# A change to a kernel

A Trainium2 kernel in raw Bass. Each change is traced through the code before it is run; then its result is given, and at the end why.

## The inputs

From the reference program:

~~~python
D_MODEL = 1024
BATCH = 1
SEQ = 256
DEPTH = 1
GRID_W = 64
CTX_LEN = 256
D_MIX = D_MODEL
CONV_CH = D_MIX // 2
CONV_WIDTH = 31
N_HEADS = 8
HEAD_DIM = (D_MIX - CONV_CH) // N_HEADS
ATTN_W = N_HEADS * HEAD_DIM
NA_ROWS = 8
NA_COLS = 16
QB_W = 16
KB_W = 32
N_EXPERTS = 16
D_EXPERT = 2048
EC_FACTOR = 2
N_MOD = 6
EPS = 1e-6
NEG_INF = -1e30
W_IN_COLS = 2 * CONV_CH + 3 * ATTN_W
DEPTH_2 = 2
CHUNK = 64
Q_BLOCK = 128
N_A_LAYERS = DEPTH_2 // 2
N_B_LAYERS = DEPTH_2 - N_A_LAYERS
NEG = -1e30
A_HEADS = 16
A_HEAD_DIM = D_MODEL // A_HEADS
IDX_HEADS = 8
IDX_DIM = 64
TOPK_MAX = 256
A_IN_COLS = A_HEADS * A_HEAD_DIM + 2 * A_HEAD_DIM + IDX_HEADS * IDX_DIM + IDX_DIM + IDX_HEADS
N_BUCKETS = 32
MAX_DISTANCE = 128
B_HEADS = 16
QK_NOPE = 64
QK_ROPE = 32
QK_DIM = QK_NOPE + QK_ROPE
V_DIM = 64
KV_LORA = 256
Q_LORA = 384
ROPE_THETA = 10000.0
D_FF = 4 * D_MODEL
_drawn_inputs = setup_inputs
def setup_inputs(seed=0):
    out = dict(first_inputs(seed))
    for name, value in second_inputs(seed + 1).items():
        if name != "x":
            out[name + "_2"] = value
    return out
def setup_inputs(seed=0):
    import zlib
    import numpy as np
    out = dict(_drawn_inputs(seed))
    spreads = {}
    factors = {'norm_mix_g': 3.491,
     'conv_b': 2.843,
     'conv_ln_g': 3.9,
     'conv_ln_b': 3.824,
     'rpb': 5.154,
     'norm_ffn_g': 2.805,
     'a_q_norm_2': 8.0,
     'a_k_norm_2': 8.0,
     'kv_norm_2': 8.0,
     'kv_lora_norm_2': 8.0,
     'k_norm_2': 8.0,
     'b_attn_norm_2': 8.0,
     'b_q_lora_norm_2': 8.0,
     'b_q_norm_2': 8.0}
    for name, (base, spread) in spreads.items():
        noise = np.random.default_rng([zlib.crc32(name.encode()), seed]).standard_normal(out[name].shape)
        drawn = base * np.exp(spread * noise) if base else spread * noise
        out[name] = jnp.asarray(drawn.astype(out[name].dtype))
    for name, factor in factors.items():
        out[name] = (out[name] * factor).astype(out[name].dtype)
    return out
~~~

## The kernel

This version passes the check below. Parts that the changes do not touch are left out, as marked.

~~~python
from contextlib import ExitStack
import numpy as np
import concourse.bass as bass
from concourse import mybir
F32 = mybir.dt.float32
F32R = mybir.dt.float32r
ALU = mybir.AluOpType
ACT = mybir.ActivationFunctionType
AX = mybir.AxisListType.X
P = 128
T = 256
NT = T // P
D = 1024
KD = D // P
# ... lines 15 to 17 left out
GRID_W = 64
# ... lines 19 to 22 left out
NA_ROWS, NA_COLS = 8, 16
HD = 64
RPB_R, RPB_C = 2 * NA_ROWS - 1, 2 * NA_COLS - 1
L_CTX = 256
N_EXP = 16
# ... lines 28 to 30 left out
HEADS = 16
# ... lines 32 to 37 left out
QK_NOPE, QK_ROPE, QK_DIM = 64, 32, 96
KV_LORA, Q_LORA = 256, 384
# ... lines 40 to 48 left out
C_MQ, C_MK, C_ALL = 880, 1136, 1392
V_C, V_CC, V_MIX, V_FFN, V_A, V_KV, V_B, V_MLP = 0, 8, 16, 24, 32, 40, 48, 56
V_CB, V_LG, V_LB, V_KVL, V_QL, V_AQ, V_AK, V_KN, V_QN, V_FIN, V_END = 72, 76, 80, 84, 86, 89, 90, 91, 92, 93, 101
def constants():
# ... lines 53 to 77 left out
    half, exact = N_BUCKETS // 2, N_BUCKETS // 4
# ... lines 79 to 84 left out
class Banks:
    def __init__(self, full, free, chunk_used):
        self.full, self.free, self.chunk_used = full, free, chunk_used
        self.fills, self.signals, self.at, self.last, self.marks = [0] * 8, [0] * 8, {}, 7, {}
# ... lines 89 to 92 left out
        self.last = b
        self.signals[b] += chunk is None
        self.at[name] = (b, self.fills[b], self.signals[b], chunk)
# ... lines 96 to 100 left out
    def filled(self, name):
        b, _, n, chunk = self.at[name]
# ... lines 103 to 105 left out
    def drain_sem(self, name):
        return self.free[self.at[name][0]]
    def wait_free(self, eng, name):
        b, n, _, _ = self.at[name]
# ... lines 110 to 117 left out
        self.eng, self.sem, self.n, self.turn = eng, sem, 0, 0
# ... lines 119 to 126 left out
def two_blocks(nc, I, out, rel_scratch):
    ctx = ExitStack()
    with ctx:
# ... lines 130 to 132 left out
        def sem(name):
            if name not in sems:
                sems[name] = ctx.enter_context(nc.semaphore(name))
            return sems[name]
# ... lines 137 to 156 left out
        bank = [ctx.enter_context(nc.psum_tensor(f"bank{b}", [P, 512], F32)) for b in range(8)]
# ... lines 158 to 199 left out
        G, Gw, gfin = cut(big, 4096, NT, 512), cut(big, 5120, NT, 512), cut(prob, 0, D)
# ... lines 201 to 215 left out
        qT2, qiT = cut(low, 0, KD, T), cut(low, 2048, 4, T)
        kpad, kipad = cut(low, 3072, NT, 3 * HD), cut(low, 3456, NT, 3 * HD)
        kT2, kiT = cut(xnf, 512, 2, T), cut(xnf, 1536, 2, T)
# ... lines 219 to 221 left out
        ckr, dq = cut(xnf, 0, NT, KV_LORA + QK_ROPE), cut(xnf, 576, NT, Q_LORA)
        ckvT, dqT = parts(low_r, 0, 2, T), parts(low_r, 1024, 3, T)
        kv = cut(mid, 0, NT, HEADS, 2 * HD)
        K3, Q3 = cut(big, 0, NT, HEADS, QK_DIM), cut(big, 3072, NT, HEADS, QK_DIM)
        q_squares = [cut(v, 0, NT, HEADS // 2, QK_DIM) for v in (browf, xnf)]
        k_squares = cut(prob, 0, NT, HEADS, QK_NOPE)
        kT3, qT3 = cut(feat, 0, HEADS, T), cut(low, 0, HEADS, T)
        MASKED = QK_DIM + NT
# ... lines 230 to 258 left out
        A_CUTS = [(1024, 1536), (1536, A_COLS), (0, 512), (512, 1024)]
# ... lines 260 to 263 left out
        dkv_c, dq_c = chunk(cols(I["w_dkv_2"], 0, KV_LORA + QK_ROPE)), chunk(cols(I["b_w_dq_2"][0], 0, Q_LORA))
        ukv_c = chunk(cols(I["w_ukv_2"], 0, HEADS * 2 * HD))
        uq_c = [chunk(cols(I["b_w_uq_2"][0], 768 * n, 768 * (n + 1))) for n in range(2)]
# ... lines 267 to 328 left out
        banks = Banks([sem(f"bank_full{b}") for b in range(8)], [sem(f"bank_free{b}") for b in range(8)], chunk_used)
# ... lines 330 to 349 left out
        N_AT = 16
# ... lines 351 to 393 left out
        def pair_groups(pre, beside={}):
            group(f"{pre}S0", f"{pre}S1")
            for i in range(N_AT + 2):
# ... lines 397 to 400 left out
                if 0 < i <= N_AT:
# ... lines 402 to 412 left out
        group("dq0", "ckvT")
        group("dq1", chunk=dq_c)
        group(*(f"ukv0{n}" for n in range(4)), "dqT0", "dqT1")
        group(*(f"ukv1{n}" for n in range(4)), chunk=ukv_c)
        for n in range(2):
# ... lines 418 to 423 stand in the diff
        banks.mark("mlp1")
        def index_group(g):
            if g < 2:
                return 0, P, range(4 * g, 4 * g + 4)
            return 1, T, range(2 * (g - 2), 2 * (g - 2) + 2)
        def pair_heads(i):
            return slice(2 * (i % 8), 2 * (i % 8) + 2)
        def head_at(i, h):
            return pair_heads(i).start + h
        def pair_rows(j):
            return slice(2 * (j % 4), 2 * (j % 4) + 2), slice(P * (j // 4), P * (j // 4 + 1))
        in_parts = [f"{g}{i}" for g, n in (("hT", 4), ("m0T", 4), ("bT", 4)) for i in range(n)]
        in_parts += ["ckvT", "dqT0", "dqT1"] + [f"m1T{i}" for i in range(4)]
# ... lines 437 to 445 left out
        def drained(name):
            b, n, _, _ = banks.at[name]
            return banks.free[b], n + 1
        def bk(name):
            return bank[banks.bank(name)]
        GATE, UP, MISC, TURN = bank[0], bank[1], bank[2], bank[3]
        SUM = bank[4:8]
# ... lines 453 to 455 left out
        norms = {n: tuple(stat(NT) for _ in range(3)) for n in ("rx", "rc", "r2", "rf", "ra", "rm0", "rb", "rm1", "rkv", "rq", "rkr")}
# ... lines 457 to 469 left out
        def _(sp):
            def stream(n, src, reuse=0, turn=0):
                if last_user(n, slot(n)):
                    sp.wait_ge(chunk_used, last_user(n, slot(n)) + turn)
                sp.dma_start(held_as(n, src), src).then_inc(slot_full[slot(n)], 16)
            sp.dma_start(ident, I["constants"][:, C_ID:C_ID + P]).then_inc(sem("ld_ident"), 16)
            sp.dma_start(x[:, :, :], I["x"][0].rearrange("(t p) d -> p t d", p=P)).then_inc(sem("ld_x"), 16)
# ... lines 477 to 484 left out
            sp.dma_start(ctxt, I["ctx"][0].rearrange("(t p) d -> p t d", p=P)).then_inc(sem("ld_ctx"), 16)
            sp.dma_start(con[:, C_TRI:C_END], I["constants"][:, C_TRI:C_END]).then_inc(sem("ld_con"), 16)
# ... lines 487 to 532 left out
        def _(pool):
            pool.memset(brow[:, 0:2, :], 0.0).then_inc(sem("brow_zero"), 1)
            pool.memset(brow2, 0.0).then_inc(sem("brow_zero"), 1)
            for v, g in ((V_KN, I["k_norm_2"].rearrange("(a d) -> a d", a=1)), (V_QN, I["b_q_norm_2"])):
                pool.dma_start(v_rows[v:v + 1, 0:QK_DIM], g).then_inc(sem("ld_gains"), 16)
                pool.dma_start(v_rows[v:v + 1, QK_DIM:P], g[:, 0:P - QK_DIM]).then_inc(sem("ld_gains"), 16)
            def weights_low(n):
                width = width_of(n)
                pool.wait_ge(sem("w_high"), split_no(n) + 1)
                pool.tensor_tensor(low_part(n, width), loaded(n, width), high(n, width).bitcast(F32), ALU.subtract)\
                    .then_inc(sem("w_low_in"), 1)
            rpb = I["rpb"]
            def bias_rows(t, h0, n, dst):
                for odd in range(2):
                    qr = 2 * t + odd
                    p0 = GRID_W * (1 - odd)
                    src = bass.AP(rpb.tensor, (h0 * RPB_R + NA_ROWS - 1 - qr) * RPB_C + NA_COLS - GRID_W,
                                  [[1, GRID_W], [RPB_R * RPB_C, n], [1, SPAN]])
                    pool.dma_start(dst[p0:p0 + GRID_W, :].rearrange("p (h c) -> p h c", c=SPAN), src).then_inc(sem("ld_bias"), 16)
# ... lines 552 to 564 left out
            pool.dma_start(gfin, gf.to_broadcast([P, D])).then_inc(sem("ld_gfin"), 16)
# ... lines 566 to 579 left out
            def heads_scaled(i):
                at, n = A_CUTS[i][0], NT * HEADS // 2
# ... lines 582 to 595 left out
            def split_both(n):
# ... lines 597 to 599 left out
                pool.wait_ge(chunk_used, last_user(n, high_slot(n)))
                for part in range(8):
                    cs = slice(width * part, width * (part + 1))
                    pool.tensor_copy(high(n, 8 * width)[:, cs], loaded(n, 8 * width)[:, cs]).then_inc(sem("w_high_pool"), 1)
                    pool.wait_ge(sem("w_high_pool"), 8 * wo3.index(n) + part + 1)
# ... lines 605 to 614 stand in the diff
        @block.scalar
        def _(act):
            link = Link(act, sem("act_order"))
            def rows(v, src, r):
                act.dma_start(v_rows[v:v + r, :], src.rearrange("(r c) -> r c", c=P)).then_inc(sem("ld_rows"), 16)
            for v, c in ((V_C, I["c"][0]), (V_CC, I["c_ctx"])):
                act.dma_start(v_rows[v:v + 8, :], c.rearrange("(r c) -> r c", c=P)).then_inc(sem("ld_c"), 16)
            rows(V_MIX, I["norm_mix_g"][0], 8)
            rows(V_FFN, I["norm_ffn_g"][0], 8)
            rows(V_A, I["a_attn_norm_2"][0], 8)
            rows(V_KV, I["kv_norm_2"], 8)
            rows(V_B, I["b_attn_norm_2"][0], 8)
            rows(V_MLP, I["mlp_norm_2"].rearrange("l d -> (l d)"), 16)
            rows(V_FIN, I["norm_final_g"], 8)
            rows(V_CB, I["conv_b"][0], 4)
            rows(V_LG, I["conv_ln_g"][0], 4)
# ... lines 631 to 633 left out
            for v, name in ((V_AQ, "a_q_norm_2"), (V_AK, "a_k_norm_2")):
                for half in range(2):
                    act.dma_start(v_rows[v:v + 1, HD * half:HD * (half + 1)], I[name]).then_inc(sem("ld_rows"), 16)
            act.dma_start(onehot[0:N_BUCKETS, :], I["bucket_rows"]).then_inc(sem("ld_rel"), 16)
            act.dma_start(rel_tab[0:N_BUCKETS, :], I["rel_bias_2"]).then_inc(sem("ld_rel"), 16)
            act.dma_start(cw_rows[0:TAPS, :], I["conv_w"][0]).then_inc(sem("ld_cw"), 16)
# ... lines 640 to 646 left out
            def rms(name, src, junk, width, ready=None, tiles=range(NT)):
                ss, rs, _ = norms[name]
                for t in tiles:
# ... lines 650 to 652 left out
                    act.activation(rs[:, t:t + 1], ss[:, t:t + 1], ACT.Sqrt, bias=eps, scale=1.0 / width)\
                        .then_inc(sem(name + "_root"), 1)
# ... lines 655 to 662 left out
            act.dma_start(rel_scratch, rel_rows[0:HEADS, :]).then_inc(sem("rel_saved"), 16)
            def weights_high(n, b=0, part=0, of=1, gain=None):
# ... lines 665 to 673 left out
                else:
                    for k in range(KD):
                        last = act.activation(split_as(n, KD, width // KD)[0][:, k, :], held_as(n, chunks[n])[:, k, :], ACT.Copy,
                                              scale=vT[:, gain + k:gain + k + 1])
# ... lines 678 to 703 left out
            act.dma_start(wr[:, :, :], I["w_router"][0].rearrange("(k p) e -> p k e", p=P)).then_inc(sem("ld_wr"), 16)
            for dst, src in ((kn_bc, I["k_norm_2"].rearrange("(a d) -> a d", a=1)), (qn_bc, I["b_q_norm_2"])):
                act.dma_start(dst[:, :], src[:, QK_NOPE:].to_broadcast([P, QK_ROPE])).then_inc(sem("ld_kn"), 16)
# ... lines 707 to 713 left out
            for i in range(2):
                act.wait_ge(*banks.filled(f"q{i}"))
                act.activation(qT1[:, 2 * i:2 * i + 2, :].rearrange("p a (t b) -> p (a t) b", t=NT)[:, :, ::-1],
                               bk(f"q{i}")[:, :].rearrange("p (a b) -> p a b", a=4), ACT.Copy, scale=HD ** -0.5).then_inc(banks.drain_sem(f"q{i}"), 1)
            weights_high(proj["v"])
            act.wait_ge(sem("rel_saved"), 16)
            def local_out(dst, name, i):
                act.wait_ge(*banks.filled(f"{name}{i}"))
                act.activation(dst[:, i, :], bk(f"{name}{i}")[:, :], ACT.Copy).then_inc(banks.drain_sem(f"{name}{i}"), 1)
# ... lines 723 to 731 left out
            def attend_local():
# ... lines 733 to 744 left out
                for j in range(N_NA):
                    if j + 1 < N_NA:
                        exps(j + 1)
                    for h in range(2):
                        act.wait_ge(*banks.filled(f"naT{j}{h}"))
                        act.activation(pT[2 * (j % 2) + h], bk(f"naT{j}{h}")[:, :].rearrange("p (a b) -> p a b", a=4),
                                       ACT.Copy).then_inc(banks.drain_sem(f"naT{j}{h}"), 1)
# ... lines 752 to 761 left out
            def attend_pairs(pre, parts_out, between=None, scale=None):
                def exp(i):
                    _, n, heads = tile_step(i)
# ... lines 765 to 770 left out
                def high_out(j):
                    rows, tokens = pair_rows(j)
                    act.wait_ge(*banks.filled(f"{pre}X{j}"))
                    act.activation(parts_out[0][:, rows, tokens],
                                   bk(f"{pre}X{j}")[:, 0:T].rearrange("p (a b) -> p a b", a=2), ACT.Copy).then_inc(sem(pre + "_hi"), 1)
                exp(0)
                for i in range(N_AT):
# ... lines 778 to 781 left out
                    act.activation(pT[i % 4][:, 0:n, :], bk(f"{pre}T{i}")[:, 0:n * P].rearrange("p (a b) -> p a b", a=n),
                                   ACT.Copy).then_inc(banks.drain_sem(f"{pre}T{i}"), 1)
# ... lines 784 to 789 left out
            def parts_high(name, dst, n=4, v=None, pairs=None):
                for i in pairs or range(n):
# ... lines 792 to 795 left out
                    else:
                        for k in (2 * i, 2 * i + 1):
                            last = act.activation(dst[0][:, k, :], bk(f"{name}{i}")[:, (k % 2) * T:(k % 2 + 1) * T], ACT.Copy,
                                                  scale=vT[:, v + k:v + k + 1])
                    last.then_inc(sem("hi_out"), 1)
            def mlp_units(layer):
# ... lines 802 to 822 left out
                for t in range(NT):
                    act.activation(cut(low, 0, NT, D)[:, t, :], x[:, t, :], ACT.Square,
                                   accum_out=norms[f"rm{layer}"][0][:, t:t + 1]).then_inc(sem(f"rm{layer}_ss"), 1)
            warm_root()
            rms("r2", x, xn, D, lambda t: [(sem("x1"), 2 * (t + 1))], [0])
            for i in (1, 3):
                act.wait_ge(*banks.filled(f"x2T{i}"))
                act.activation(xT2[:, 2 * i:2 * i + 2, :], bk(f"x2T{i}")[:, :].rearrange("p (a b) -> p a b", a=2),
                               ACT.Copy).then_inc(banks.drain_sem(f"x2T{i}"), 1)
            rms("r2", x, xn, D, lambda t: [(sem("x1"), 2 * (t + 1))], [1])
            act.wait_ge(sem("lg_max"), 1)
            for t in range(NT):
                last = act.activation(aff[:, t, :], logits[:, t, :], ACT.Exp, bias=lg_m[:, t:t + 1],
                                      accum_out=lg_s[:, t:t + 1])
            last.then_inc(sem("lg_exp"), 1)
# ... lines 838 to 846 stand in the diff
            act.wait_ge(sem("attn_gain"), 1)
            def half_square(t, d):
# ... lines 849 to 858 stand in the diff
            weights_high(pa_c[1])
            for t in range(NT):
                half_square(t, 0)
            weights_high(pa_c[2])
            ss, rs, _ = norms["rf"]
            z_ss, z_root, _ = norms["ra"]
            act.wait_ge(sem("rf_halves"), 2 * NT)
            for t in range(NT):
                act.wait_ge(sem("x_gained"), t + 1)
                last = act.activation(xn[:, t, :], x[:, t, :], ACT.Square, accum_out=z_ss[:, t:t + 1])
            link(last)
            act.wait_ge(sem("ra_eps"), 1)
            for t in range(NT):
                act.activation(z_root[:, t:t + 1], z_ss[:, t:t + 1], ACT.Sqrt, bias=ra_eps[:, t:t + 1], scale=1.0 / D)\
                    .then_inc(sem("ra_root"), 1)
            act.activation(rs, ss, ACT.Sqrt, bias=eps, scale=1.0 / D).then_inc(sem("rf_root"), 1)
            ra = norms["ra"][2]
            act.wait_ge(sem("ra"), 1)
            def project_out(i):
                a, b = A_CUTS[i]
                act.wait_ge(*banks.filled(f"pa{i}1"))
                act.activation(pa[:, 1, a:b], bk(f"pa{i}1")[:, 0:b - a], ACT.Copy, scale=ra[:, 1:2]).then_inc(banks.drain_sem(f"pa{i}1"), 1)
            def head_rms(name, n, scale, count):
                act.wait_ge(sem(name + "_ss"), count)
                act.activation(hs[1][:, 0:n], hs[0][:, 0:n], ACT.Sqrt, bias=eps, scale=scale)\
                    .then_inc(sem(name + "_root"), 1)
            def query_squares(i, tiles=range(NT)):
                at = A_CUTS[i][0]
# ... lines 887 to 891 left out
            def query_root(i):
# ... lines 893 to 895 left out
                act.activation(hs[1][:, cs], hs[0][:, cs], ACT.Sqrt, bias=eps, scale=1.0 / HD).then_inc(sem("q_root"), 1)
# ... lines 897 to 899 left out
            act.activation(mask_r, ident, ACT.Copy, scale=NEG).then_inc(sem("mask_r"), 1)
            weights_high(pa_c[3])
            act.wait_ge(*banks.filled("kiT"))
            act.activation(kiT, bk("kiT")[:, :].rearrange("p (a b) -> p a b", a=2), ACT.Copy).then_inc(banks.drain_sem("kiT"), 1)
# ... lines 904 to 915 left out
            def queries_out(pair):
                for i in pair:
                    act.wait_ge(*banks.filled(f"q2T{i}"))
                    act.activation(qT2[:, 2 * i:2 * i + 2, :], bk(f"q2T{i}")[:, :].rearrange("p (a b) -> p a b", a=2), ACT.Copy,
                                   scale=vT[:, V_AQ:V_AQ + 1]).then_inc(banks.drain_sem(f"q2T{i}"), 1)
# ... lines 921 to 934 left out
            weights_high(dq_c, gain=V_B)
            parts_high("bT", hb)
            rms("rb", x, xn, D, lambda t: [(sem("xm0"), 2 * (t + 1))], [1])
            weights_high(ukv_c)
            def latents_high(name, dst, v, k0, nk):
                act.wait_ge(*banks.filled(name))
                for k in range(nk):
                    last = act.activation(dst[0][:, k0 + k, :], bk(name)[:, k * T:(k + 1) * T], ACT.Copy,
                                          scale=vT[:, v + k0 + k:v + k0 + k + 1])
                last.then_inc(sem("hi_out"), 1)
            rms("rkv", ckr, cut(prob, 0, NT, KV_LORA), KV_LORA, lambda t: [drained(f"ckr{t}")])
            ss_kr = norms["rkr"][0]
            for t in range(NT):
                last = act.activation(cut(prob, 1300, NT, QK_ROPE)[:, t, :], ckr[:, t, KV_LORA:], ACT.Square,
# ... lines 949 to 956 stand in the diff
                for n in range(4):
                    act.wait_ge(*drained(f"ukv{t}{n}"))
                act.activation(k_squares[:, t, :, :], kv[:, t, :, 0:QK_NOPE], ACT.Square).then_inc(sem("k_squares"), 1)
            latents_high("dqT0", dqT, V_QL, 0, 2)
# ... lines 961 to 979 stand in the diff
            query_latents(0, [1])
            query_latents(1, range(NT))
            act.wait_ge(sem("qk_gain"), 1)
            def heads_out(name, dst, v, pairs):
                for i in pairs:
                    act.wait_ge(*banks.filled(f"{name}{i}"))
                    act.activation(dst[0:QK_DIM, 2 * i:2 * i + 2, :],
                                   bk(f"{name}{i}")[0:QK_DIM, :].rearrange("p (a b) -> p a b", a=2), ACT.Copy,
                                   scale=vT[0:QK_DIM, v:v + 1]).then_inc(banks.drain_sem(f"{name}{i}"), 1)
            heads_out("k3T", kT3, V_KN, range(4))
            act.wait_ge(sem("q3_ss"), 2)
            act.activation(qs[1], qs[0], ACT.Sqrt, bias=eps, scale=1.0 / QK_DIM).then_inc(sem("q3_root"), 1)
            heads_out("k3T", kT3, V_KN, range(4, 8))
            def la_between(i):
                if i == LATE_TURN:
                    heads_out("q3T", qT3, V_QN, (6, 7))
# ... lines 996 to 1003 left out
        def _(pe):
# ... lines 1005 to 1009 left out
            def end(ins, name):
                ins.then_inc(chunk_used if banks.at[name][3] is not None else banks.fill_sem(name), 1)
# ... lines 1012 to 1194 left out
            def attend_pairs(pre, scores, outputs, token_out, order, between=None):
# ... lines 1196 to 1198 left out
                def turn_out(j):
                    rows, tokens = pair_rows(j)
                    t = j // 4
                    pe.wait_ge(*drained(f"{pre}O{8 * t + rows.stop - 1}"))
# ... lines 1203 to 1269 left out
            def sum_begin(t, d):
                banks.wait_all_free(pe, "sums", [4 + 2 * t + d])
                return pe.matmul(SUM[2 * t + d][:, :], ident, x[:, t, 512 * d:512 * d + 512], start=True, stop=False,
                                 skip_group_check=True)
# ... lines 1274 to 1277 left out
            for k in range(KD):
# ... lines 1279 to 1281 left out
                last = pe.matmul(bk("lgT")[32 * j:32 * j + 32, 0:T], sc[:, k, :], xT2[:, k, :], start=(k < 4), stop=(k >= 4),
                                 skip_group_check=True)
# ... lines 1284 to 1316 left out
            def expert(e, first, turn, slots=None):
                for t in range(NT):
                    if slots:
                        pe.wait_ge(slots, t + 1)
                    for k in range(KD):
                        last = pe.matmul(MISC[:, k * CAP:(k + 1) * CAP],
                                         xn[:, t, 2 * P * (k // 2) + k % 2:2 * P * (k // 2 + 1):2],
                                         G[:, t, bass.ds(e * CAP, CAP)], start=(t == 0 and k == 0), stop=(t == NT - 1),
                                         skip_group_check=True)
# ... lines 1326 to 1358 left out
                for t in range(NT):
# ... lines 1360 to 1362 left out
                    last.then_inc(sem("ex_sum"), 1)
# ... lines 1364 to 1404 left out
            for name, src in (("kiT", kipad), ("kT", kpad)):
                banks.wait_free(pe, name)
                for half in range(2):
                    for t in range(NT):
                        last = pe.transpose(bk(name)[:, half * T + t * P:half * T + (t + 1) * P],
                                            src[:, t, HD * (1 - half):HD * (3 - half)], ident)
# ... lines 1411 to 1420 left out
            def sa_scores(i):
                t, n, _ = tile_step(i)
                s = bk(f"saS{i}")
                if i == 0:
# ... lines 1425 to 1432 stand in the diff
                              selm_r[:, t, 0:n].unsqueeze(1).to_broadcast([P, 2, n]),
                              start=False, stop=True, skip_group_check=True), f"saS{i}")
            project(2, [1])
            project(3)
# ... lines 1437 to 1505 left out
            def turn_latents(name, k0, nk, src):
                banks.wait_free(pe, name)
                for k in range(nk):
                    for t in range(NT):
                        last = pe.transpose(bk(name)[:, k * T + t * P:k * T + (t + 1) * P],
                                            src[:, t, (k0 + k) * P:(k0 + k + 1) * P], ident)
# ... lines 1512 to 1515 left out
            def keys_values(t):
                for n in range(4):
                    token_major_split(f"ukv{t}{n}", ckvT, [w[:, :, 512 * n:512 * (n + 1)] for w in split_as(ukv_c, 2, 2048)],
                                      t * P, 512)
# ... lines 1520 to 1532 stand in the diff
            pe.wait_ge(*drained("dqT1"))
            for n in range(2):
                need_split(uq_c[n])
                for t in range(NT):
                    for m in range(2):
                        token_major_split(f"uq{t}{2 * n + m}", dqT,
                                          [w[:, :, 384 * m:384 * (m + 1)] for w in split_as(uq_c[n], 3, 768)], t * P, 384)
            def turn_heads(name, src, ready, pairs):
                pe.wait_ge(*ready)
                for i in pairs:
                    banks.wait_free(pe, f"{name}{i}")
                    for j in range(2):
                        for t in range(NT):
                            c = j * T + t * P
                            last = pe.transpose(bk(f"{name}{i}")[0:QK_DIM, c:c + P], src[:, t, 2 * i + j, :], ident)
                    end(last, f"{name}{i}")
# ... lines 1549 to 1555 stand in the diff
            def la_scores(i):
                t, n, _ = tile_step(i)
# ... lines 1558 to 1563 stand in the diff
                                     kT3[0:MASKED, hh, 0:n], start=True, stop=True)
                end(last, f"laS{i}")
            def la_values(i, h, b):
                return kv[:, b, head_at(i, h), HD:]
            attend_pairs("la", la_scores, la_values, bo, ident, la_between)
# ... lines 1569 to 1572 left out
        def _(dve):
            link = Link(dve, sem("dve_order"))
            def split(ap, a):
                return ap.rearrange("p (a b) -> p a b", a=a)
            def normed(name, dst, src, width, t):
                _, rs, rr = norms[name]
                dve.wait_ge(sem(name + "_root"), t + 1)
                link(dve.reciprocal(rr[:, t:t + 1], rs[:, t:t + 1]))
                return dve.tensor_scalar(dst[:, t, 0:width], src[:, t, 0:width], rr[:, t:t + 1], None, ALU.mult)
# ... lines 1582 to 1599 left out
            def weights_low(n, turn=0, part=0, of=1):
                width = width_of(n)
                cs = slice(width * part // of, width * (part + 1) // of)
                if part == 0:
                    dve.wait_ge(sem("w_high"), high_no(n) + 1 + turn)
                last = dve.tensor_tensor(low_part(n, width)[:, cs], loaded(n, width)[:, cs], high(n, width)[:, cs].bitcast(F32),
                                         ALU.subtract)
                if part == of - 1:
                    last.then_inc(sem("w_low"), 1)
# ... lines 1609 to 1620 left out
            dve.tensor_tensor(vT[:, V_A + 4:V_A + KD], vT[:, V_A + 4:V_A + KD], vT[:, V_FIN + 4:V_FIN + KD], ALU.mult)\
                .then_inc(sem("attn_gain"), 1)
            for t in range(NT):
                normed("rx", xn, x, D, t).then_inc(sem("rx_xn"), 1)
# ... lines 1625 to 1629 left out
            def mod_columns(r):
                dve.wait_ge(*banks.filled(f"modT{r}"))
                src = bk(f"modT{r}")[:, :].rearrange("p (c j g) -> p c j g", c=4, j=4)[:, :, :, 0:2]
                dve.tensor_copy(modT[:, r, :, :, :], src).then_inc(banks.drain_sem(f"modT{r}"), 1)
# ... lines 1634 to 1640 left out
            dve.tensor_copy(rel_rows[0:HEADS, :], bk("rel")[0:HEADS, 0:REL]).then_inc(banks.drain_sem("rel"), 1)
            dve.wait_ge(*banks.filled("cw"))
            dve.tensor_copy(cw[:, :, :], split(bk("cw")[:, :], 4)[:, :, 0:TAPS]).then_inc(banks.drain_sem("cw"), 1)
# ... lines 1644 to 1657 left out
            for who, name in enumerate(("xT", "cT")):
# ... lines 1659 to 1669 left out
                if who == 0:
                    for t in range(NT):
                        normed("rc", ctxt, ctxt, D, t).then_inc(sem("rc_xn"), 1)
# ... lines 1673 to 1705 left out
            def broadcast_row(i):
                dve.wait_ge(*banks.filled(f"bc{i}"))
                rows = slice(0, P) if i < 2 else slice(64 * (i - 2), 64 * (i - 1))
                dst = g1bc[:, 512 * i:512 * (i + 1)] if i < 2 else g2y[rows, :]
                dve.tensor_copy(dst, bk(f"bc{i}")[rows, :]).then_inc(banks.drain_sem(f"bc{i}"), 1)
# ... lines 1711 to 1762 left out
            def attend_pairs(pre, add_biases, token_out, parts_out, between=None, scales=None):
                def maxima(i):
                    _, n, _ = tile_step(i)
                    s = split(bk(f"{pre}S{i}")[:, 0:2 * n], 2)
                    dve.wait_ge(*banks.filled(f"{pre}S{i}"))
                    if add_biases:
                        add_biases(i, s)
                    last = dve.tensor_reduce(at_m[:, i % 4, :], s, AX, ALU.max, negate=True)
                    if scales:
                        link(last)
                        last = dve.tensor_tensor(at_m[:, i % 4, :], at_m[:, i % 4, :], scales(i), ALU.mult)
                    last.then_inc(sem(pre + "_max"), 1)
                def output(i):
                    dve.wait_ge(*drained(f"{pre}S{i}"))
                    link(dve.reciprocal(at_r[:, i % 4, :], at_s[:, i % 4, :]))
                    dve.wait_ge(*banks.filled(f"{pre}O{i}"))
                    first = HD * head_at(i, 0)
                    dve.tensor_tensor(split(token_out[:, i // 8, first:first + 2 * HD], 2), split(bk(f"{pre}O{i}")[:, 0:2 * HD], 2),
                                      at_r[:, i % 4, :].unsqueeze(2).to_broadcast([P, 2, HD]), ALU.mult)                        .then_inc(banks.drain_sem(f"{pre}O{i}"), 1)
                def low_out(j):
                    rows, tokens = pair_rows(j)
                    dve.wait_ge(sem(pre + "_hi"), j + 1)
                    dve.tensor_tensor(parts_out[1][:, rows, tokens], split(bk(f"{pre}X{j}")[:, 0:T], 2),
# ... lines 1786 to 1794 stand in the diff
                        low_out((i - 4) // 2)
                    if between:
                        between(i)
                output(N_AT - 1)
# ... lines 1799 to 1824 left out
            for t in range(NT):
                for n in range(2):
# ... lines 1827 to 1840 left out
                    if (t, n) == (1, 0):
                        normed("r2", xn, x, D, 0).then_inc(sem("r2_xn"), 1)
            for i in (0, 2):
                dve.wait_ge(*banks.filled(f"x2T{i}"))
                dve.tensor_copy(xT2[:, 2 * i:2 * i + 2, :], split(bk(f"x2T{i}")[:, :], 2)).then_inc(banks.drain_sem(f"x2T{i}"), 1)
            dve.wait_ge(*banks.filled("lgT"))
            dve.tensor_copy(lgT_sb, bk("lgT")[:, 0:T]).then_inc(banks.drain_sem("lgT"), 1)
            _, r2_root, r2 = norms["r2"]
# ... lines 1849 to 1860 left out
            dve.tensor_tensor(aff, aff, lg_r.unsqueeze(2).to_broadcast([P, NT, N_EXP]), ALU.mult).then_inc(sem("aff"), 1)
            dve.tensor_scalar(xn[:, 1, :], x[:, 1, :], r2[:, 1:2], None, ALU.mult).then_inc(sem("r2_xn"), 1)
            def take_largest(values, rest, m8, rounds):
                for r in rounds:
                    src = rest if r else values
# ... lines 1866 to 1868 left out
            dve.tensor_copy(affT, bk("affT")[0:N_EXP, 0:T]).then_inc(banks.drain_sem("affT"), 1)
# ... lines 1870 to 1880 left out
            dve.tensor_copy(mk, split(bk("mkT")[:, 0:NT * N_EXP], NT)).then_inc(banks.drain_sem("mkT"), 1)
            dve.wait_ge(*drained("mkT"))
            dve.wait_ge(*banks.filled("pos"))
            dve.tensor_tensor(posm, split(bk("pos")[:, 0:NT * N_EXP], NT), mk, ALU.mult).then_inc(banks.drain_sem("pos"), 1)
            dve.wait_ge(*drained("pos"))
            link(dve.scalar_tensor_tensor(out=posm, in0=posm, scalar=-1.0, in1=mk, op0=ALU.add, op1=ALU.add))
            for t in range(NT):
                dve.tensor_tensor(split(G[:, t, :], N_EXP), iota.unsqueeze(1).to_broadcast([P, N_EXP, CAP]),
                                  posm[:, t, :].unsqueeze(2).to_broadcast([P, N_EXP, CAP]), ALU.is_equal).then_inc(sem("slots"), 1)
# ... lines 1890 to 1896 left out
            with dve.Fori(0, N_EXP) as e:
                link.turn = e * 1
                dve.tensor_copy(gst, Gw[:, :, bass.ds(e * CAP, CAP)].unsqueeze(2).to_broadcast([P, NT, 4, CAP]))\
                    .then_inc(sem("ex_stage"), 1)
                dve.wait_ge(sem("ex_gather"), e + 1)
                link(dve.tensor_tensor(xsT, split(MISC[:, 0:T], KD), AB2[:, 0, :].unsqueeze(2).to_broadcast([P, KD, CAP]), ALU.mult))
                dve.tensor_tensor(xsT, xsT, AB2[:, 1, :].unsqueeze(2).to_broadcast([P, KD, CAP]), ALU.add)\
# ... lines 1904 to 1910 left out
                dve.tensor_copy(hidT, split(TURN[:, :], 4)).then_inc(sem("ex_hidT"), 1)
                dve.wait_ge(chunk_used, e * PER_EXP + FIRST_EXP + 12)
                dve.tensor_tensor(ysb, TURN[:, :], g2y, ALU.mult).then_inc(sem("ex_y"), 1)
            assert link.n == n0 + 1
# ... lines 1915 to 1930 stand in the diff
                dve.wait_ge(sem("rf_halves"), t + 1)
                dve.tensor_tensor(x[:, t, 512:1024], x[:, t, 512:1024], gfin[:, 512:1024], ALU.mult).then_inc(sem("x_gained"), 1)
            weights_low(pa_c[2])
            dve.wait_ge(sem("rf_halves"), 2 * NT)
            link(dve.tensor_tensor(ss, half_ss[:, :, 0], half_ss[:, :, 1], ALU.add))
            dve.tensor_scalar(ra_eps, ss, EPS / D, EPS * EPS, ALU.mult, ALU.add).then_inc(sem("ra_eps"), 1)
            _, z_root, ra = norms["ra"]
            dve.wait_ge(sem("ra_root"), NT)
            dve.reciprocal(ra, z_root).then_inc(sem("ra"), 1)
# ... lines 1940 to 1947 left out
            def key_norm():
# ... lines 1949 to 1951 left out
                dve.tensor_reduce(hs[0][:, 0:NT], split(k2, NT), AX, ALU.add).then_inc(sem("qk_ss"), 1)
# ... lines 1953 to 1964 left out
            def query_scale(i):
# ... lines 1966 to 1968 left out
                dve.reciprocal(hs[2][:, cs], hs[1][:, cs]).then_inc(sem("q_scale"), 1)
# ... lines 1970 to 2031 left out
            def sa_bias(i, s):
                t, n, _ = tile_step(i)
# ... lines 2034 to 2051 left out
            def mlp(layer, done):
# ... lines 2053 to 2082 left out
                link(dve.reciprocal(r2, r_eps))
                for t in range(NT):
                    for d in range(2):
# ... lines 2086 to 2090 left out
                        dve.scalar_tensor_tensor(out=xs, in0=SUM[2 * t + d][:, :], scalar=r2[:, t:t + 1], in1=xs,
                                                 op0=ALU.mult, op1=ALU.add).then_inc(sem(done), 1)
                if layer == 0:
                    gained_low(dq_c, V_B, range(0, 3))
            residual("ao")
            mlp(0, "xm0")
            parts_low("bT", hb)
            gained_low(dq_c, V_B, range(3, KD))
# ... lines 2099 to 2105 stand in the diff
                    dve.tensor_scalar(dst[:, t, :], bk(f"{name}{t}")[:, 0:width], rb[:, t:t + 1], None, ALU.mult)\
                        .then_inc(banks.drain_sem(f"{name}{t}"), 1)
            def latents_low(name, dst, v, k0, nk):
                dve.wait_ge(*hi_out(name))
                for k in range(nk):
                    last = lo_part(dst, k0 + k, bk(name)[:, k * T:(k + 1) * T], v)
                last.then_inc(banks.drain_sem(name), 1)
# ... lines 2113 to 2126 stand in the diff
            def tiles(v, n):
                return v.unsqueeze(1).to_broadcast([P, NT, n])
            link(dve.tensor_tensor(kr, ckr[:, :, KV_LORA:], tiles(kn_bc[:, :], QK_ROPE), ALU.mult))
            dve.tensor_tensor(kr2[:, :, 0:half], kr[:, :, half:], sin[:, :, 0:half], ALU.mult)
            link(dve.tensor_tensor(kr2[:, :, half:], kr[:, :, 0:half], sin[:, :, half:], ALU.mult))
            link(dve.tensor_tensor(kr, kr, cos, ALU.mult))
            link(dve.tensor_tensor(kr, kr, kr2, ALU.add))
# ... lines 2134 to 2146 stand in the diff
            def key_sums(t):
                dve.wait_ge(sem("k_squares"), t + 1)
                dve.wait_ge(sem("kr_ss"), 1)
                s = split(ss, NT)[:, t, :]
                link(dve.tensor_reduce(s, k_squares[:, t, :, :], AX, ALU.add))
                return dve.tensor_scalar(s, s, norms["rkr"][0][:, t:t + 1], None, ALU.add)
            key_sums(0)
            weights_low(uq_c[1])
            kn = kv.rearrange("p t h c -> p (t h) c")[:, :, 0:QK_NOPE]
            key_sums(1).then_inc(sem("k3_ss"), 1)
            dve.wait_ge(sem("k3_root"), 1)
            rr = hs[2][:, 0:NT * HEADS]
            link(dve.reciprocal(rr, hs[1][:, 0:NT * HEADS]))
            dve.tensor_tensor(K3.rearrange("p t h c -> p (t h) c")[:, :, 0:QK_NOPE], kn,
                              rr.unsqueeze(2).to_broadcast([P, NT * HEADS, QK_NOPE]), ALU.mult)
# ... lines 2162 to 2173 left out
            def query_turn(part):
                if part:
                    dve.wait_ge(sem("q3"), 1)
                qr = Q3[:, :, hn * part:hn * part + hn, QK_NOPE:]
                rot = cut(prob, 1536 * part, NT, hn, QK_ROPE)
                def heads(v, n):
                    return v.unsqueeze(2).to_broadcast([P, NT, hn, n])
                dve.tensor_tensor(rot[:, :, :, 0:half], qr[:, :, :, half:], heads(sin[:, :, 0:half], half), ALU.mult)
                link(dve.tensor_tensor(rot[:, :, :, half:], qr[:, :, :, 0:half], heads(sin[:, :, half:], half), ALU.mult))
                link(dve.tensor_tensor(qr, qr, heads(cos, QK_ROPE), ALU.mult))
                dve.tensor_tensor(qr, qr, rot, ALU.add).then_inc(sem("q3"), 1)
            def heads_out(name, dst, v, pairs):
                for i in pairs:
                    dve.wait_ge(*banks.filled(f"{name}{i}"))
                    dve.tensor_scalar(dst[0:QK_DIM, 2 * i:2 * i + 2, :], split(bk(f"{name}{i}")[0:QK_DIM, :], 2),
                                      vT[0:QK_DIM, v:v + 1], None, ALU.mult).then_inc(banks.drain_sem(f"{name}{i}"), 1)
            queries_held(0)
# ... lines 2191 to 2203 stand in the diff
                n = HEADS * (i // 8) + head_at(i, 0)
                return qs[2][:, n:n + 2]
            attend_pairs("la", None, bo, boT, la_between, la_scales)
            residual("bo")
# ... lines 2208 to 2231 left out
~~~

## The check

Each version is built for the chip and then run in the instruction-level simulator with its race detector on. The run must end, and the outputs must be finite and agree with the reference within bounds. A version can fail by a data race, a semaphore race, a deadlock, NaN or inf, wrong values, a read of memory that it has not written, or a refusal by the build. The simulator fills memory that was never written with NaN and refuses most reads of bytes that still belong to an earlier tile.

## Change 1, to the kernel above

~~~diff
--- before.py
+++ after.py
@@ -418,6 +418,7 @@
             group(*(f"uq{t}{2 * n + m}" for t in range(NT) for m in range(2)), chunk=uq_c[n])
         group(*(f"k3T{i}" for i in range(4)), *(f"q3T{i}" for i in range(4)), *(f"k3T{i}" for i in range(4, 8)))
         LATE_TURN = 1
+        MASK_LATE = (4, 10)
         pair_groups("la", {LATE_TURN: [f"q3T{i}" for i in range(4, 8)]})
         out_groups("bo", wo3)
         group(*(f"m1T{i}" for i in range(4)), among=range(2, 6))
@@ -605,10 +606,14 @@
                     last = pool.tensor_tensor(low_part(n, 8 * width)[:, cs], loaded(n, 8 * width)[:, cs],
                                               high(n, 8 * width)[:, cs].bitcast(F32), ALU.subtract)
                 last.then_inc(sem("w_low_pool"), 1)
-            for rows, at, after in ((kT3, C_MK, dq_c), (qT3, C_MQ, uq_c[1])):
+            def mask_rows(dst, at, h0, h1, after, signal):
                 pool.wait_ge(chunk_used, after + 1)
-                pool.dma_start(rows[QK_DIM:MASKED, :, :], I["constants"][0:NT, at:at + T].unsqueeze(1).to_broadcast([NT, HEADS, T]))\
-                    .then_inc(sem("ld_mask"), 16)
+                src = I["constants"][0:NT, at:at + T].unsqueeze(1).to_broadcast([NT, h1 - h0, T])
+                pool.dma_start(dst[QK_DIM:MASKED, h0:h1, :], src).then_inc(sem(signal), 16)
+            mask_rows(kT3, C_MK, 0, HEADS, dq_c, "ld_mask")
+            mask_rows(qT3, C_MQ, 0, MASK_LATE[0], ukv_c, "ld_mask")
+            mask_rows(qT3, C_MQ, MASK_LATE[1], HEADS, ukv_c, "ld_mask")
+            mask_rows(qT3, C_MQ, *MASK_LATE, uq_c[1], "ld_mask_late")
             split_both(wo3[0])
             split_both(wo3[1])
             split_low(first_mlp[1])
@@ -838,9 +843,6 @@
             with act.Fori(0, N_EXP) as e:
                 act.wait_ge(chunk_used, e * PER_EXP + FIRST_EXP + 4)
                 act.activation(sgx, GATE[:, :], ACT.Silu).then_inc(sem("ex_silu"), 1)
-            for t in range(NT):
-                act.wait_ge(sem("ex_sum"), NT * (N_EXP - 1) + t + 1)
-                act.activation(x[:, t, 512:1024], SUM[2 * t + 1][:, :], ACT.Copy).then_inc(sem("x_out1"), 1)
             warm_root()
             act.wait_ge(*loads(pa_c[0]))
             act.wait_ge(chunk_used, last_user(pa_c[0], high_slot(pa_c[0])))
@@ -849,10 +851,17 @@
                 act.wait_ge(sem(f"x_out{d}"), t + 1)
                 act.activation(xn[:, t, 512 * d:512 * d + 512], x[:, t, 512:1024] if d else SUM[2 * t][:, :], ACT.Square,
                                accum_out=half_ss[:, t, d:d + 1]).then_inc(sem("rf_halves"), 1)
-            for i in range(4):
+            def first_high(i):
                 cs = slice(SLOT // 4 * i, SLOT // 4 * (i + 1))
                 act.activation(high(pa_c[0], SLOT)[:, cs], loaded(pa_c[0], SLOT)[:, cs], ACT.Copy)\
                     .then_inc(sem("w_high" if i == 3 else "pa_high"), 1)
+            for t in range(NT):
+                first_high(t)
+                act.wait_ge(sem("ex_sum"), NT * (N_EXP - 1) + t + 1)
+                act.activation(x[:, t, 512:1024], SUM[2 * t + 1][:, :], ACT.Copy).then_inc(sem("x_out1"), 1)
+            for i in range(4):
+                if i >= 2:
+                    first_high(i)
                 parts_high("hT", hA2, v=V_A, pairs=[i])
                 if i in (1, 2):
                     half_square(i - 1, 1)
@@ -949,8 +958,8 @@
                                       accum_out=ss_kr[:, t:t + 1])
             last.then_inc(sem("kr_ss"), 1)
             q_junk = cut(prob, 512, NT, Q_LORA)
+            latents_high("ckvT", ckvT, V_KVL, 0, 2)
             rms("rq", dq, q_junk, Q_LORA, lambda t: [drained(f"dq{t}")], [0])
-            latents_high("ckvT", ckvT, V_KVL, 0, 2)
             weights_high(uq_c[0])
             rms("rq", dq, q_junk, Q_LORA, lambda t: [drained(f"dq{t}")], [1])
             def key_squares(t):
@@ -961,19 +970,22 @@
             latents_high("dqT1", dqT, V_QL, 2, 1)
             key_squares(0)
             weights_high(uq_c[1])
+            rkv, rq = norms["rkv"][2], norms["rq"][2]
+            act.wait_ge(sem("rkv"), 1)
             for n in range(4):
                 act.wait_ge(*banks.filled(f"ukv1{n}"))
                 act.activation(kv[:, 1, 4 * n:4 * n + 4, :], bk(f"ukv1{n}")[:, :].rearrange("p (a b) -> p a b", a=4),
-                               ACT.Copy).then_inc(banks.drain_sem(f"ukv1{n}"), 1)
+                               ACT.Copy, scale=rkv[:, 1:2]).then_inc(banks.drain_sem(f"ukv1{n}"), 1)
             key_squares(1)
+            act.wait_ge(sem("rq"), 1)
             def query_latents(half, tiles):
                 for t in tiles:
                     for m in range(2):
                         g, h = f"uq{t}{2 * half + m}", 8 * half + 4 * m
                         src = bk(g)[:, 0:4 * QK_DIM].rearrange("p (a b) -> p a b", a=4)
                         act.wait_ge(*banks.filled(g))
-                        act.activation(Q3[:, t, h:h + 4, :], src, ACT.Copy)
-                        act.activation(q_squares[half][:, t, 4 * m:4 * m + 4, :], src, ACT.Square)\
+                        act.activation(Q3[:, t, h:h + 4, :], src, ACT.Copy, scale=rq[:, t:t + 1])
+                        act.activation(q_squares[half][:, t, 4 * m:4 * m + 4, :], src, ACT.Square, scale=rq[:, t:t + 1])\
                             .then_inc(banks.drain_sem(g), 1)
             query_latents(0, [0])
             head_rms("k3", NT * HEADS, 1.0 / QK_DIM, 1)
@@ -1425,8 +1437,10 @@
                     pe.wait_ge(*drained("kT"))
                 if i in (0, 4):
                     pe.wait_ge(*drained(f"q2T{i // 2 + 1}"))
-                pe.matmul(s[:, 0:2 * n], qT2[:, i % 8, t * P:(t + 1) * P], kT2[:, :, 0:n], start=True, stop=False,
-                          skip_group_check=True)
+                for h in range(2):
+                    rows = slice(HD * h, HD * (h + 1))
+                    pe.matmul(s[:, h * n:(h + 1) * n], qT2[rows, i % 8, t * P:(t + 1) * P], kT2[rows, h, 0:n], start=(h == 0),
+                              stop=False, skip_group_check=True)
                 if i % 8 == 0:
                     pe.wait_ge(sem("selected"), t + 1)
                 end(pe.matmul(s[:, 0:2 * n].rearrange("p (a b) -> p a b", a=2), mask_r,
@@ -1520,13 +1534,15 @@
             down_product(dkv_c, "ckr", KV_LORA + QK_ROPE, 0, "bT")
             down_product(dkv_c, "ckr", KV_LORA + QK_ROPE, 1)
             down_product(dq_c, "dq", Q_LORA, 0)
-            pe.wait_ge(sem("ckv_n"), 1)
+            for t in range(NT):
+                pe.wait_ge(*drained(f"ckr{t}"))
             turn_latents("ckvT", 0, 2, ckr)
             down_product(dq_c, "dq", Q_LORA, 1)
             pe.wait_ge(*drained("ckvT"))
             need_split(ukv_c)
             keys_values(0)
-            pe.wait_ge(sem("dq_n"), 1)
+            for t in range(NT):
+                pe.wait_ge(*drained(f"dq{t}"))
             turn_latents("dqT0", 0, 2, dq)
             turn_latents("dqT1", 2, 1, dq)
             keys_values(1)
@@ -1549,7 +1565,7 @@
             turn_heads("k3T", K3, (sem("k3"), 1), range(4))
             turn_heads("q3T", Q3, (sem("q3"), 1), range(4))
             turn_heads("k3T", K3, (sem("k3"), 1), range(4, 8))
-            pe.wait_ge(sem("ld_mask"), 32)
+            pe.wait_ge(sem("ld_mask"), 16 * 3)
             def la_between(i):
                 if i == LATE_TURN:
                     turn_heads("q3T", Q3, (sem("q3"), 2), range(4, 8))
@@ -1558,6 +1574,8 @@
                 if t == 0:
                     pe.wait_ge(*drained(f"k3T{i}"))
                     pe.wait_ge(*drained(f"q3T{i}"))
+                    if i == MASK_LATE[0] // 2:
+                        pe.wait_ge(sem("ld_mask_late"), 16)
                 for h in range(2):
                     hh = head_at(i, h)
                     last = pe.matmul(bk(f"laS{i}")[:, h * n:(h + 1) * n], qT3[0:MASKED, hh, t * P:(t + 1) * P],
@@ -1786,9 +1804,10 @@
                                       parts_out[0][:, rows, tokens].bitcast(F32), ALU.subtract)\
                         .then_inc(banks.drain_sem(f"{pre}X{j}"), 1)
                 maxima(0)
+                maxima(1)
                 for i in range(N_AT):
-                    if i + 1 < N_AT:
-                        maxima(i + 1)
+                    if i + 2 < N_AT:
+                        maxima(i + 2)
                     if i:
                         output(i - 1)
                     if i >= 4 and i % 2 == 0:
@@ -1915,16 +1934,21 @@
             link.turn, link.n = 0, n0 + N_EXP
             ss, rs, rr = norms["rf"]
             dve.wait_ge(sem("ld_gfin"), 16)
-            for t in range(NT):
-                dve.wait_ge(sem("ex_sum"), NT * (N_EXP - 1) + t + 1)
-                dve.tensor_tensor(x[:, t, 0:512], SUM[2 * t][:, :], gfin[:, 0:512], ALU.mult).then_inc(sem("x_out0"), 1)
-            dve.wait_ge(sem("attn_gain"), 1)
-            for i in range(4):
+            def first_low(i):
                 cs = slice(SLOT // 4 * i, SLOT // 4 * (i + 1))
                 dve.wait_ge(*((sem("w_high"), split_no(pa_c[0]) + 1) if i == 3 else (sem("pa_high"), i + 1)))
                 dve.tensor_tensor(low_part(pa_c[0], SLOT)[:, cs], loaded(pa_c[0], SLOT)[:, cs],
                                   high(pa_c[0], SLOT)[:, cs].bitcast(F32), ALU.subtract)\
                     .then_inc(sem("w_low" if i == 3 else "pa_low"), 1)
+            for t in range(NT):
+                dve.wait_ge(sem("ex_sum"), NT * (N_EXP - 1) + t + 1)
+                dve.tensor_tensor(x[:, t, 0:512], SUM[2 * t][:, :], gfin[:, 0:512], ALU.mult).then_inc(sem("x_out0"), 1)
+                if t == 0:
+                    first_low(0)
+            dve.wait_ge(sem("attn_gain"), 1)
+            for i in range(4):
+                if i:
+                    first_low(i)
                 parts_low("hT", hA2, v=V_A, pairs=[i])
             weights_low(pa_c[1])
             for t in range(NT):
@@ -2099,7 +2123,6 @@
             _, rb_root, rb = norms["rb"]
             dve.wait_ge(sem("rb_root"), NT)
             link(dve.reciprocal(rb, rb_root))
-            weights_low(ukv_c)
             def latents_out(name, dst, width, tiles=range(NT)):
                 for t in tiles:
                     dve.wait_ge(*banks.filled(f"{name}{t}"))
@@ -2113,14 +2136,16 @@
             latents_out("ckr", ckr, KV_LORA + QK_ROPE)
             for t in range(NT):
                 dve.wait_ge(*drained(f"ckr{t}"))
-            for t in range(NT):
-                last = normed("rkv", ckr, ckr, KV_LORA, t)
-            last.then_inc(sem("ckv_n"), 1)
+            weights_low(ukv_c)
             latents_out("dq", dq, Q_LORA, [0])
-            dve.wait_ge(*drained("dq0"))
-            normed("rq", dq, dq, Q_LORA, 0)
             latents_low("ckvT", ckvT, V_KVL, 0, 2)
-            latents_out("dq", dq, Q_LORA, [1])
+            def latent_factor(name):
+                _, root, r = norms[name]
+                dve.wait_ge(sem(name + "_root"), NT)
+                dve.reciprocal(r, root).then_inc(sem(name), 1)
+                dve.wait_ge(sem(name), 1)
+                return r
+            rkv = latent_factor("rkv")
             dve.wait_ge(sem("ld_kn"), 32)
             half = QK_ROPE // 2
             cos, sin = (con[:, c:c + NT * QK_ROPE].rearrange("p (t c) -> p t c", t=NT) for c in (C_COS, C_SIN))
@@ -2134,13 +2159,13 @@
             dve.tensor_tensor(cos, cos, tiles(qn_bc[:, :], QK_ROPE), ALU.mult)
             dve.tensor_tensor(sin[:, :, 0:half], sin[:, :, 0:half], tiles(qn_bc[:, half:], half), ALU.mult)
             link(dve.tensor_tensor(sin[:, :, half:], sin[:, :, half:], tiles(qn_bc[:, 0:half], half), ALU.mult))
+            latents_out("dq", dq, Q_LORA, [1])
             weights_low(uq_c[0])
-            dve.wait_ge(*drained("dq1"))
-            normed("rq", dq, dq, Q_LORA, 1).then_inc(sem("dq_n"), 1)
             for n in range(4):
                 dve.wait_ge(*banks.filled(f"ukv0{n}"))
-                dve.tensor_copy(kv[:, 0, 4 * n:4 * n + 4, :], split(bk(f"ukv0{n}")[:, :], 4))\
+                dve.tensor_scalar(kv[:, 0, 4 * n:4 * n + 4, :], split(bk(f"ukv0{n}")[:, :], 4), rkv[:, 0:1], None, ALU.mult)\
                     .then_inc(banks.drain_sem(f"ukv0{n}"), 1)
+            latent_factor("rq")
             latents_low("dqT0", dqT, V_QL, 0, 2)
             latents_low("dqT1", dqT, V_QL, 2, 1)
             ss = hs[0][:, 0:NT * HEADS]
@@ -2191,13 +2216,12 @@
             query_turn(0)
             query_sums(0)
             queries_held(1)
+            query_turn(1)
             query_sums(1)
             heads_out("q3T", qT3, V_QN, range(4))
             dve.wait_ge(sem("q3_root"), 1)
             link(dve.reciprocal(qs[2], qs[1]))
             def la_between(i):
-                if i == LATE_TURN - 1:
-                    query_turn(1)
                 if i == LATE_TURN:
                     heads_out("q3T", qT3, V_QN, (4, 5))
             def la_scales(i):
~~~

### Trace

**Step 1. Inventory, in diff order.**
- `MASK_LATE = (4, 10)`: a constant.
- Pool: the `qT3` mask rows (partitions 96 and 97) go from one DMA to three. Signals are `ld_mask` and `ld_mask_late`; gates are `ukv_c` and `uq_c[1]`.
- ACT: the copies out of `SUM[2t+1]` move after `warm_root` and interleave with `first_high(0)` and `first_high(1)`.
- ACT: `latents_high("ckvT")` goes ahead of `rms("rq", …, [0])`.
- ACT: waits on `rkv` and `rq`; scales on the `ukv1`, `Q3` and `q_squares` outputs.
- PE: `sa_scores` becomes two 64-row matmuls.
- PE: waits on `ckv_n` and `dq_n` become bank drains; mask waits are 48 and 16.
- DVE: `maxima` runs two ahead.
- DVE: `first_low(0)` sits between the `x_out0` products.
- DVE: `weights_low(ukv_c)` moves, latents are no longer normalised in place, `latent_factor` is added, `ukv0` is scaled, and `query_turn(1)` moves earlier.

**Step 2. Mask rows against the latents in `low`.**
Each head of `qT3` takes 256 columns of `low`. `ckvT = parts(low_r, 0, 2, T)` holds two parts of 512 columns, so 0..1023, heads 0..3. `dqT = parts(low_r, 1024, 3, T)` holds two parts of 768, so 1024..2559, heads 4..9. The early DMAs cover heads 0..3 and 10..15. They wait for `chunk_used >= ukv_c + 1`, and the group with `chunk=ukv_c` is `ukv1*`, the last readers of `ckvT`. Heads 4..9 wait for `uq_c[1] + 1`, after the last read of `dqT`. The column ranges match exactly. Columns 2560..4095 held `qiT` and `kpad`, whose printed PE readers come well before.

**Step 3. Mask signals.**
`ld_mask` receives `kT3` plus two `qT3` DMAs, 48, and PE waits `16 * 3`. Only the full total is used, so sharing is harmless. The late DMA adds 16 to its own semaphore. `la_scores(2)` reads heads 4 and 5, and `MASK_LATE[0] // 2` is 2, with t = 0. Pairs 0 and 1 use heads 0..3, and later pairs follow on the PE queue. The Pool gate depends only on `uq` products that precede the attention, so no cycle forms.

**Step 4. End of the experts.**
Can ACT's `first_high(0)` overwrite a slot in use? `act.wait_ge(chunk_used, last_user(pa_c[0], high_slot(pa_c[0])))` still precedes it. ACT then runs high 0, x_out1 0, high 1, x_out1 1, high 2, high 3. DVE runs x_out0 0, low 0 (waits `pa_high >= 1`), x_out0 1, then low 1..3. `pa_high` reaches 3 and `w_high` rises on i = 3, as before. `half_square(0,1)` comes after `x_out1`. ACT's first step needs nothing from DVE's `x_out0`, so no loop. The body of `low_part` is left out; its slot mapping is not altered.

**Step 5. Moving the normalisation.**
`ckr` now stays at `product * rb`. Are the products still right? A row factor commutes with the product. `ukv0` output rows are tile-0 tokens, scaled `rkv[:, 0:1]`; `ukv1` uses `rkv[:, 1:2]`. `Q3` takes `rq[:, t:t+1]`, and the Square applies its scale before squaring, so `q_squares` matches `Q3`. The rope part of `ckr` lies beyond `KV_LORA` and was never normalised. Values agree.

**Step 6. Order of those factors.**
`latent_factor` waits for `_root >= 2`, takes the reciprocal, increments `sem(name)` and waits on it. That closes DVE's own scalar read; ACT waits for the same semaphore. ACT's `rms("rkv")` needs only the `ckr` drains. For `rq`, tile 1 needs `dq1` drained. DVE drains it before `weights_low(uq_c[0])`, whose high half ACT writes before it waits for `dq1`. PE turns `ckr` after both `ckr` drains and `dq` after both `dq` drains. PE issues dq0, then ckvT; DVE drains dq0 before `latents_low("ckvT")`. `need_split(ukv_c)` comes after the `ckvT` drain, and `weights_low(ukv_c)` is ahead of it on DVE. The orders of `hi_out` and `w_low` are kept.

**Step 7. `query_turn(1)` earlier.**
It waits for `q3 >= 1`, supplied by part 0, and uses `prob` columns 1536..2047. `k_squares` readers precede it on DVE through `k3_ss` and `k3_root`. `queries_held(1)` precedes it; its body is left out. PE's late turn waits for `q3 >= 2`, now met sooner. `query_sums` ran after `query_turn(0)` for part 0, so the shape is symmetric.

**Step 8. Two maxima ahead.**
Slots are `i % 4`. At i = 0 slot 2 is written; at i = 2, `maxima(4)` rewrites slot 0. `output(0)` ran at i = 1 after `drained(S0)`, so `exp(0)` has read it. At i = 13, `maxima(15)` writes slot 3, last used by step 11, whose `output(11)` ran at i = 12. That closes the reuse. For supply, `group(S0, S1)` and the loop over `N_AT + 2` suggest that PE works two scores ahead, but those lines are left out. In `la`, `maxima(4)` at i = 2 needs q3T4, drained in DVE's `between(1)`, earlier. In `sa`, `S8` needs `selected >= 2` and is now wanted at i = 6; the line that raises `selected` is left out. A late selection would hang here, but nothing printed shows one.

**Step 9. The split `sa_scores`.**
For `kT2`, half 0 turns columns 64..191 of the three-wide `kpad` and half 1 columns 0..127, so keys stand in rows 0..63 and 64..127. The slices `kT2[rows, h]` pick just these. h = 0 starts and clears the bank's bits; h = 1 with `start=False` overwrites its cleared columns; the mask matmul accumulates. Both operands begin at partition 0 or 64. Values are right.

**Step 10. Row tiles in one bank.**
The two matmuls are different row tiles writing the same bank in all quadrants, with no wait between. The PSUM page of the Trainium skill says that two TensorE writes from different row tiles of one tiling mode into one bank × quadrant raise a collision on the chip. That is a real hazard. The check is a simulator with a race detector; both writes are on one engine, in queue order, to disjoint columns. Whether its detector models row tiles is not shown. This remains the leading doubt.

**Step 11. Weighing.**
Ranges, counts and factors close. Open are the row-tile pair in `saS` (a bank conflict if modelled) and the unseen supply of `selected` and `S(i+2)` (a hang). The riskiest new access whose closing line is visible is the early mask write over `ckvT`, closed by `pool.wait_ge(chunk_used, after + 1)` with `ukv_c`. The forecast leans to a pass, with a bank conflict as the main alternative.

Verdict before the run: it passes the check (chance of passing: 60 in 100).

### Result

The version failed with a data race.

~~~text
PsumBankConflict: PSUM bank conflict (core 0): PE WRITE(bank4) and the earlier PE WRITE(bank4) both use PSUM bank 4, partitions 0-31, and nothing orders them: the earlier instruction is PE instruction #3168 and engine PE is only synchronized with PE instructions through #3167. PSUM collision: two Tensor Engine matmuls from different row tiles (stationary operands at SBUF partitions 0 and 64, tiling mode 64x128) write the same PSUM bank quadrant (partitions 0-127 and 0-127) without ordering. The PE array runs different row tiles of one tiling mode concurrently; on trn2 this is NRT error 1004 (PSUM_COLLISION) at 4 or more fp32 columns per matmul and silently wrong sums at 1-2 columns.
Prior Instruction I-3301 :  PE Matmult wait:S[bank_free3]>=15 out=[dt.float32@bank4_set:[[512, 128], [1, 128]]] in=[dt.float32@xn_set+512:[[2048, 64], [1, 128]], dt.float32@low_set:[[4096, 64], [1, 128]]] start_tensor_calc=True stop_tensor_calc=False tile_size=(64, 128) tile_position=(0, 0) 
Current Instruction I-3302 :  PE Matmult out=[dt.float32@bank4_set+128:[[512, 128], [1, 128]]] in=[dt.float32@xn_set+131840:[[2048, 64], [1, 128]], dt.float32@low_set+262144:[[4096, 64], [1, 128]]] start_tensor_calc=False stop_tensor_calc=False tile_size=(64, 128) tile_position=(64, 0) 
~~~

## Trying a fix

Step 10 found this: prior I-3301 is the h=0 matmul at tile_position (0, 0), current I-3302 the h=1 matmul at (64, 0), both writing bank4 unordered. One full-row matmul removes the pair; a semaphore wait would instead serialise the halves.

~~~diff
--- before.py
+++ after.py
@@ -1438,8 +1438,6 @@
                 if i in (0, 4):
                     pe.wait_ge(*drained(f"q2T{i // 2 + 1}"))
-                for h in range(2):
-                    rows = slice(HD * h, HD * (h + 1))
-                    pe.matmul(s[:, h * n:(h + 1) * n], qT2[rows, i % 8, t * P:(t + 1) * P], kT2[rows, h, 0:n], start=(h == 0),
-                              stop=False, skip_group_check=True)
+                pe.matmul(s[:, 0:2 * n], qT2[:, i % 8, t * P:(t + 1) * P], kT2[:, :, 0:n], start=True, stop=False,
+                          skip_group_check=True)
                 if i % 8 == 0:
                     pe.wait_ge(sem("selected"), t + 1)
~~~

The full-row matmul uses all 128 rows of qT2 and the zero-padded kT2, so each saS bank gets one score write and then the full-row mask write, with no row-tile pair left. It adds no semaphore or count. The rest of the change stays. The remaining risk is a fault that the race hid, chiefly maxima(8) now wanted at i = 6 while the line that raises `selected` is left out. A pass is more likely than not. Chance of passing: 77 in 100.

The patched version passed the check.

The run confirms that one full-row score matmul removes the collision, and that the rest of the change, two-ahead `maxima` included, passes with it; the patched version was not run on a chip. The patch cures the fault and gives up only the split of `sa_scores`. The patched version is change 1 without that hunk, so its run tested the other hunks together and none of them by itself. The forecast's "zero-padded kT2" rests on left-out lines that fill `kpad`; the pass agrees with it.

## Why change 1 failed

The rule is in the Trainium skill's PSUM page: different row tiles of one tiling mode run concurrently, and two of them may not write one bank and quadrant unsynchronised, disjoint columns included. Before the change a single 128-row matmul wrote the scores, and the mask matmul after it spans 128 rows too. The fault is real on a chip: the page measured error 1004 at four or more fp32 columns per matmul, and each of the two reported matmuls writes 128.

The trace in hindsight. Step 10 found the exact pair and rule, then declined to apply it: "Whether its detector models row tiles is not shown." Being on one engine in queue order was set against a page that says this very case collides, and the check lists a data race among its failures. The slices `rows = slice(HD * h, HD * (h + 1))` with no wait between the two calls were enough to forecast the failure.

Step 11 then ranked that hazard below a pass. Step 9's "Values are right" holds on a chip only if the two writes are ordered.

Step 2's reader claim for columns 2560..4095 was not closed by the printed code: the PE transposes from `kpad` and `kipad` are printed, but no reader of `qiT` is, and the step does not name `kipad`, which is cut from `low` at column 3456. Its ranges for `ckvT` and `dqT` recount correctly. The possible hang of Step 8, over `selected` and the scores two ahead, did not occur in the patched version, which keeps `maxima(i + 2)`.

To carry over. When a matmul is split into row tiles of one tiling mode, here partitions 0-63 and 64-127, check whether any two of them write the same PSUM bank and quadrant with no wait or explicit drain between them: queue order on TensorE does not order different row tiles of one tiling mode, even for disjoint columns.
